# A change to a kernel

A Trainium2 kernel in raw Bass. Each change is traced through the code before it is run; then its result is given, and at the end why.

## The inputs

From the reference program:

~~~python
D_MODEL = 1024
BATCH = 1
SEQ = 256
DEPTH = 2
CHUNK = 64
Q_BLOCK = 128
D_FF = 2816
EPS = 1e-6
MLA_HEADS = 8
MLA_NOPE = 64
MLA_ROPE = 32
MLA_QK = MLA_NOPE + MLA_ROPE
MLA_V = 64
Q_LORA = 256
KV_LORA = 128
ROPE_BASE = 10000.0
RWKV_HEADS = 8
RWKV_HEAD = 64
RWKV_W = RWKV_HEADS * RWKV_HEAD
DECAY_LORA = 64
A_LORA = 64
GATE_LORA = 160
GN_EPS = 64e-5
MLA_W = MLA_HEADS * MLA_V
MIX_W = MLA_W + RWKV_W
MLA_IN = Q_LORA + KV_LORA + MLA_ROPE
RWKV_SIZES = (RWKV_W, DECAY_LORA, RWKV_W, RWKV_W, A_LORA, GATE_LORA)
RWKV_IN = sum(RWKV_SIZES)
N_IN = MLA_IN + RWKV_IN
kernel_name = 'hybrid_mla_rwkv7_macaron_encoder'
f32 = jnp.float32
_drawn_inputs = setup_inputs
def setup_inputs(seed: int = 0) -> dict:
    key = jax.random.key(seed)
    ks = jax.random.split(key, 40)
    cnt = [0]
    L = DEPTH
    def nxt():
        kk = ks[cnt[0]]
        cnt[0] += 1
        return kk
    def nrm(shape, scale):
        return jax.random.normal(nxt(), shape, jnp.float32) * scale
    def gain(shape):
        return 1.0 + nrm(shape, 0.05)
    def unif(shape, lo, hi):
        return jax.random.uniform(nxt(), shape, jnp.float32, lo, hi)
    return {
        'x': nrm((BATCH, SEQ, D_MODEL), 1.0),
        'ffn1_norm': gain((L, D_MODEL)),
        'ffn1_w_gate': nrm((L, D_MODEL, D_FF), D_MODEL ** -0.5),
        'ffn1_w_up': nrm((L, D_MODEL, D_FF), D_MODEL ** -0.5),
        'ffn1_w_down': nrm((L, D_FF, D_MODEL), D_FF ** -0.5),
        'mix_norm': gain((L, D_MODEL)),
        'w_in': nrm((L, D_MODEL, N_IN), D_MODEL ** -0.5),
        'q_lat_norm': gain((L, Q_LORA)),
        'w_q_up': nrm((L, Q_LORA, MLA_HEADS * MLA_QK), Q_LORA ** -0.5),
        'kv_lat_norm': gain((L, KV_LORA)),
        'w_kv_up': nrm((L, KV_LORA, MLA_HEADS * (MLA_NOPE + MLA_V)), KV_LORA ** -0.5),
        'q_norm': gain((L, MLA_QK)),
        'k_norm': gain((L, MLA_QK)),
        'shift_mu': unif((L, RWKV_IN), 0.0, 1.0),
        'w0': unif((L, RWKV_W), -4.0, 0.0),
        'w2': nrm((L, DECAY_LORA, RWKV_W), 0.5 * DECAY_LORA ** -0.5),
        'a0': nrm((L, RWKV_W), 0.1),
        'a2': nrm((L, A_LORA, RWKV_W), A_LORA ** -0.5),
        'g2': nrm((L, GATE_LORA, RWKV_W), GATE_LORA ** -0.5),
        'k_k': 0.85 + nrm((L, RWKV_W), 0.05),
        'k_a': gain((L, RWKV_W)),
        'r_k': nrm((L, RWKV_HEADS, RWKV_HEAD), 0.1),
        'gn_gain': gain((L, RWKV_W)),
        'gn_bias': nrm((L, RWKV_W), 0.02),
        'out_norm_mla': gain((L, MLA_W)),
        'out_norm_rwkv': gain((L, RWKV_W)),
        'w_out': nrm((L, MIX_W, D_MODEL), MIX_W ** -0.5),
        'ffn2_norm': gain((L, D_MODEL)),
        'ffn2_w_gate': nrm((L, D_MODEL, D_FF), D_MODEL ** -0.5),
        'ffn2_w_up': nrm((L, D_MODEL, D_FF), D_MODEL ** -0.5),
        'ffn2_w_down': nrm((L, D_FF, D_MODEL), D_FF ** -0.5),
    }
def setup_inputs(seed=0):
    import zlib
    import numpy as np
    out = dict(_drawn_inputs(seed))
    spreads = {}
    factors = {'k_k': 2.86, 'gn_bias': 3.239, 'ffn2_norm': 2.701}
    for name, (base, spread) in spreads.items():
        noise = np.random.default_rng([zlib.crc32(name.encode()), seed]).standard_normal(out[name].shape)
        drawn = base * np.exp(spread * noise) if base else spread * noise
        out[name] = __import__('jax').numpy.asarray(drawn.astype(out[name].dtype))
    for name, factor in factors.items():
        out[name] = (out[name] * factor).astype(out[name].dtype)
    return out
~~~

## The kernel

This version passes the check below. Parts that the changes do not touch are left out, as marked.

~~~python
from contextlib import ExitStack
import numpy as np
import concourse.bass as bass
from concourse import mybir
F32 = mybir.dt.float32
F32R = mybir.dt.float32r
BF16 = mybir.dt.bfloat16
I32 = mybir.dt.int32
ALU = mybir.AluOpType
ACT = mybir.ActivationFunctionType
AX_X = mybir.AxisListType.X
P = 128
SEQ, D, DEPTH, F = 256, 1024, 2, 2816
DT, FT = D // P, F // P
H, NOPE, ROPE, DV = 8, 64, 32, 64
QK = NOPE + ROPE
QL, KVL = 256, 128
RW, HEAD, C = 512, 64, 64
NC = SEQ // C
HP = RW // P
G = NC * HP
# ... lines 22 to 29 left out
EPS, GN_EPS = 1e-6, 64e-5
DECAY = float(np.exp(-0.5))
SCALE = float(QK) ** -0.5
# ... lines 33 to 44 left out
ROW = {}
# ... lines 46 to 64 left out
    row, col = (i % C)[:, None], np.arange(C)[None, :]
# ... lines 66 to 87 left out
        self.sem, self.names, self.n = sem, names, 0
        assert len(set(names)) == len(names)
    def at(self, rnd, name):
        return rnd * len(self.names) + (self.names.index(name) + 1)
    def step(self, name):
        assert self.names[self.n % len(self.names)] == name, (name, self.names[self.n % len(self.names)])
        self.n += 1
        return 1
# ... lines 96 to 127 left out
LO, UP = slice(0, 64), slice(64, 128)
def newton(prefix):
    return [f"{prefix}_{s}" for s in ("shift", "seed") + tuple(f"{x}{i}" for i in range(3) for x in ("sq", "err", "y"))]
# ... lines 131 to 137 stand in the diff
    return [f"mask{p}", f"max{p}", f"nmax{p}"]
def pair(name):
# ... lines 140 to 174 stand in the diff
    with ExitStack() as ctx:
# ... lines 176 to 179 left out
        bank = [ctx.enter_context(nc.psum_tensor(f"bank{i}", [P, 512], F32)) for i in range(8)]
# ... lines 181 to 189 left out
        xhi = sb("xhi", [P, DT, SEQ], F32R)
        xlo = sb("xlo", [P, DT, SEQ], F32R)
# ... lines 192 to 196 left out
        root = sb("root", [P, 3, 32])
        R = sb("R", [P, SEQ])
        scaled = sb("scaled", [P, 2, SEQ])
        ymr = sb("ymr", [P, 2])
        zeros = sb("zeros", [P, 512], BF16)
        E = sb("E", [P, G, C + 1])
        stat = sb("stat", [P, 256])
# ... lines 204 to 219 left out
        rT, kT, vT, zl, ta, lc, kk, sc, einv, kmod, gT, bonus = (unit(i) for i in range(12))
        w2a2 = unit(10)[:, 0:RW]
        kf = unit(10)
# ... lines 223 to 226 left out
        b_tok, k_tok, v_tok = (tokens[:, i] for i in range(3))
        tC, pC, uC = stacks(6), stacks(7), stacks(1)
        rec = unit(3).rearrange("p (s h i) -> p s h i", s=4, h=HP)
        yT, yN, ysc = unit(6), unit(5), unit(14)
        lat = unit(14)[:, 0:768].rearrange("p (t n) -> p t n", t=3)
        lat_sq = unit(15)[:, 0:768].rearrange("p (t n) -> p t n", t=3)
        qk = soft[:].rearrange("p (s g d) -> p s g d", s=2, g=2 * H)
# ... lines 234 to 242 left out
        ymla = unit(9).rearrange("p (t n) -> p t n", t=2)
        rqs = stat[:, 40:56]
        xlat = [sb(f"xlat{i}", [P, 3, SEQ], F32R) for i in range(2)]
        scrap2 = unit(1)
# ... lines 247 to 249 left out
        def con(name):
            lo, hi = CONST[name]
            return cst[:, lo:hi]
        ident = con("ident")
        def col(name, i=0):
            return prm[:, ROW[name] + i:ROW[name] + i + 1]
# ... lines 256 to 270 left out
        mix_dve, mix_act, mix_pe = Steps(sem("mix_dve"), MIX_V), Steps(sem("mix_act"),
                                                                       MIX_A), Steps(sem("mix_pe"), MIX_P)
# ... lines 273 to 386 left out
        def _(act):
# ... lines 388 to 431 left out
            def mixing(l):
                def ahead(i):
                    name = MIX_BLOCKS[i]
                    split(mix_block(l, name), block_width(name),
                          (half_in[name], 16 * (l + 1)) if name in half_in else None)
                def mu(t):
                    i = RW_TILES.index(t) % 2
                    act.wait_ge(mix_dve.sem, mix_dve.at(l, f"pr_{t}"))
                    nc.scalar.activation(shift[:, i, 1:SEQ + 1], scaled[:, i, :], ACT.Copy,
                                         scale=col(*mu_col(t))).then_inc(mix_act.sem, mix_act.step(f"mu_{t}"))
# ... lines 442 to 475 left out
                for t in range(2):
                    ins = nc.scalar.activation(junk[:, 1, t, NOPE:QK], kpe[:, t, :], ACT.Square,
                                               accum_out=stat[:, 32 + t:33 + t])
                ins.then_inc(mix_act.sem, mix_act.step("kpsq"))
                ahead(10), mu("k2")
                act.wait_ge(mix_dve.sem, mix_dve.at(l, "lat_n"))
# ... lines 482 to 492 left out
                nc.scalar.activation(zl, zl, ACT.Identity, bias=half[:, 16:17],
                                     scale=-DECAY / 2).then_inc(mix_act.sem, mix_act.step("lw"))
                act.wait_ge(mix_dve.sem, mix_dve.at(l, "sh_k3"))
                for j in range(4):
                    ins = nc.scalar.activation(sc[:, SEQ * j:SEQ * (j + 1)], kT[:, SEQ * j:SEQ * (j + 1)], ACT.Square,
                                               scale=col("k_k", j))
                ins.then_inc(mix_act.sem, mix_act.step("kksq"))
# ... lines 500 to 507 left out
                ins.then_inc(mix_act.sem, mix_act.step("kv_e"))
                ahead(13), mu("r0")
                act.wait_ge(mix_act.sem, mix_act.at(l, "kv_e"))
# ... lines 511 to 520 left out
                act.wait_ge(mix_dve.sem, mix_dve.at(l, "lc"))
                lc_g = lc.rearrange("p (g i) -> p g i", g=G)
                nc.scalar.activation(E[:, :, 1:C + 1], lc_g, ACT.Exp).then_inc(mix_act.sem, mix_act.step("E"))
                nc.scalar.activation(einv, lc, ACT.Exp, scale=-1.0).then_inc(mix_act.sem, mix_act.step("einv"))
# ... lines 525 to 533 stand in the diff
                    ins = nc.scalar.activation(kf[:, SEQ * j:SEQ * (j + 1)], ta[:, SEQ * j:SEQ * (j + 1)], ACT.Identity,
                                               bias=half[:, 8 + j:9 + j], scale=half[:, 12 + j:13 + j])
                ins.then_inc(mix_act.sem, mix_act.step("kf"))
                ahead(19), mu("v0")
# ... lines 538 to 546 left out
                act.wait_ge(mix_dve.sem, mix_dve.at(l, "sh_g0"))
                nc.scalar.activation(lora[:, 1, :], lora[:, 1, :], ACT.Tanh, scale=0.5)
                nc.scalar.activation(lora[64:96, 2, :], lora[64:96, 2, :], ACT.Tanh,
                                     scale=0.5).then_inc(mix_act.sem, mix_act.step("gs0"))
# ... lines 551 to 556 left out
                def kept_tokens(name, dst):
                    for b in range(2):
                        act.wait_ge(mix_pe.sem, mix_pe.at(l, f"{name}_{b}"))
                        nc.scalar.activation(dst[:, 8 * b:8 * b + 8, :], bank[6 + b][:].rearrange("p (g i) -> p g i", g=8),
                                             ACT.Copy).then_inc(mix_act.sem, mix_act.step(f"{name}_{b}"))
                def kept_qk(m):
                    hq, s = m // 2, m % 2
                    for t in range(2):
                        act.wait_ge(mix_pe.sem, mix_pe.at(l, f"Q{m}_{t}"))
# ... lines 566 to 572 stand in the diff
                kept_p(2)
                kept_p(3)
                act.wait_ge(mix_dve.sem, mix_dve.at(l, "k_c"))
# ... lines 576 to 596 left out
                act.wait_ge(mix_dve.sem, mix_dve.at(l, "yc"))
                nc.scalar.activation(ysc, yT, ACT.Square).then_inc(mix_act.sem, mix_act.step("gsq"))
                kept_prob(3)
                kept_prob(4)
                kept_prob(5)
# ... lines 602 to 614 stand in the diff
                for j in range(HP):
                    nc.scalar.activation(xhi[:, 4 + j, :], yN[:, SEQ * j:SEQ * (j + 1)], ACT.Copy,
                                         scale=col("out_norm_rwkv", j)).then_inc(mix_act.sem, mix_act.step(f"yhi{4 + j}"))
                nc.scalar.activation(ysc, yN, ACT.Square).then_inc(mix_act.sem, mix_act.step("rsq"))
# ... lines 619 to 626 left out
        def _(dve):
# ... lines 628 to 634 left out
            def rsqrt(st, rnd, prefix, n, dst=None):
                v, y, t = (root[:, i, 0:n] for i in range(3))
                def did(name, ins):
                    ins.then_inc(st.sem, st.step(f"{prefix}_{name}"))
                    dve.wait_ge(st.sem, st.at(rnd, f"{prefix}_{name}"))
                did("shift", V_.tensor_scalar(t.bitcast(I32), v.bitcast(I32), 1, None, ALU.logical_shift_right))
                did("seed",
                    V_.tensor_scalar(y.bitcast(I32), t.bitcast(I32), -1.0, float(0x5F3759DF), ALU.mult,
                                     ALU.add))
                for i in range(3):
                    did(f"sq{i}", V_.tensor_tensor(t, y, y, ALU.mult))
                    did(f"err{i}", V_.scalar_tensor_tensor(t, t, -0.5, v, ALU.mult, ALU.mult))
                    did(f"y{i}", V_.scalar_tensor_tensor(dst if dst is not None and i == 2 else y, t, 1.5, y,
                                                         ALU.add, ALU.mult))
# ... lines 649 to 736 left out
            def mixing(l):
                def ahead(i):
                    split(mix_block(l, MIX_BLOCKS[i]), block_width(MIX_BLOCKS[i]))
                def tiles(v, j):
                    return v[:, SEQ * j:SEQ * (j + 1)]
# ... lines 742 to 745 left out
                def eight(v, b):
                    return v[:, 8 * b:8 * b + 8, :]
                def bank8(i):
                    return bank[i][:].rearrange("p (g i) -> p g i", g=8)
# ... lines 750 to 758 left out
                def scale(t):
                    i = RW_TILES.index(t)
                    if i >= 2:
                        dve.wait_ge(mix_dve.sem, mix_dve.at(l, f"sh_{RW_TILES[i - 2]}"))
                    dve.wait_ge(w_used, mixed(l, t))
                    V_.tensor_tensor(scaled[:, i % 2, :], bank[MIX_TILES.index(t) % 4][:, 0:SEQ], R[:],
                                     ALU.mult).then_inc(mix_dve.sem, mix_dve.step(f"pr_{t}"))
                def mixed_with_last(t):
                    i = RW_TILES.index(t)
                    dve.wait_ge(mix_act.sem, mix_act.at(l, f"mu_{t}"))
                    m = ROW[mu_col(t)[0]] + mu_col(t)[1] - ROW["mu_r"]
                    V_.scalar_tensor_tensor(dest[t], scaled[:, i % 2, :], omm[:, m:m + 1],
                                            shift[:, i % 2, 0:SEQ], ALU.mult, ALU.add).then_inc(mix_dve.sem, mix_dve.step(f"sh_{t}"))
# ... lines 772 to 807 left out
                ins.then_inc(mix_dve.sem, mix_dve.step("lat_n"))
# ... lines 809 to 813 left out
                kg, kr, km, km2 = (v.rearrange("p (t d) -> p t d", t=2) for v in (kpe_g, kpe_r, kpe_m, kpe_m2))
                V_.tensor_tensor(kg, kpe[:], qkgain[:, 1:2, :].to_broadcast((P, 2, ROPE)),
                                 ALU.mult).then_inc(mix_dve.sem, mix_dve.step("kg"))
                dve.wait_ge(mix_dve.sem, mix_dve.at(l, "kg"))
# ... lines 818 to 822 left out
                                 ALU.mult).then_inc(mix_dve.sem, mix_dve.step("kr_m"))
                dve.wait_ge(mix_dve.sem, mix_dve.at(l, "kr_m"))
                V_.tensor_tensor(kr[:, :, lo_half], km[:, :, lo_half], km2[:, :, lo_half], ALU.subtract)
                V_.tensor_tensor(kr[:, :, hi_half], km[:, :, hi_half], km2[:, :, hi_half],
                                 ALU.add).then_inc(mix_dve.sem, mix_dve.step("kr"))
                dve.wait_ge(mix_act.sem, mix_act.at(l, "lat_hi"))
# ... lines 829 to 839 stand in the diff
                    kv = bank[4 + j][:].rearrange("p (h d) -> p h d", h=4)
                    h0 = H * t + 4 * hf
# ... lines 842 to 848 stand in the diff
                dve.wait_ge(mix_dve.sem, mix_dve.at(l, "kkms"))
                rsqrt(mix_dve, l, "kk", 16)
                V_.tensor_copy(sc.rearrange("p (g i) -> p g i", g=16),
                               root[:, 1, 0:16].unsqueeze(2).to_broadcast((P, 16, 64))).then_inc(mix_dve.sem, mix_dve.step("kkw"))
# ... lines 853 to 855 left out
                for j in range(4):
                    ins = V_.scalar_tensor_tensor(tiles(kk, j), tiles(kT, j), col("k_k", j),
                                                  bank[4 + j // 2][:, SEQ * (j % 2):SEQ * (j % 2 + 1)], ALU.mult, ALU.mult)
                ins.then_inc(mix_dve.sem, mix_dve.step("kk"))
# ... lines 860 to 867 stand in the diff
                        ins = fn(c)
                    return ins
                per_chunk(lambda c: V_.scalar_tensor_tensor(grouped(AR[:, :, 0, :])[:, c], chunked(kk)[:, c],
                                                            -1.0, E_c[:, c, :, 0:C], ALU.mult,
                                                            ALU.mult)).then_inc(mix_dve.sem, mix_dve.step("a_c"))
                dve.wait_ge(mix_dve.sem, mix_dve.at(l, "kk2"))
# ... lines 874 to 884 stand in the diff
                                     ALU.mult).then_inc(mix_dve.sem, mix_dve.step(f"p1a{b}"))
                for b in range(2):
# ... lines 887 to 912 stand in the diff
                    for b in range(2):
                        dve.wait_ge(mix_pe.sem, mix_pe.at(l, f"u{k}_{b}"))
                        V_.tensor_tensor(eight(uC, b), bank8(4 + b), lev,
# ... lines 916 to 919 left out
                def kept_gram(name):
                    for b in range(2):
                        c = b + (2 if name == "gl" else 0)
                        dve.wait_ge(mix_pe.sem, mix_pe.at(l, f"{name}_{b}"))
                        V_.tensor_tensor(M2[:, 4 * c:4 * c + 4],
                                         bank[6 + b][:].rearrange("p (g s i) -> p g s i", g=4, s=2),
# ... lines 926 to 934 stand in the diff
# ... lines 935 to 942 left out
                dve.wait_ge(mix_dve.sem, mix_dve.at(l, "rqs"))
# ... lines 944 to 973 left out
                dve.wait_ge(mix_dve.sem, mix_dve.at(l, "k_c"))
# ... lines 975 to 978 left out
                dve.wait_ge(mix_act.sem, mix_act.at(l, "gs0"))
                V_.tensor_scalar(lora[:, 1, :], lora[:, 1, :], 0.5, 0.5, ALU.mult,
                                 ALU.add).then_inc(mix_dve.sem, mix_dve.step("gs0"))
# ... lines 982 to 1020 left out
                dve.wait_ge(mix_dve.sem, mix_dve.at(l, "ye1"))
                dve.wait_ge(mix_pe.sem, mix_pe.at(l, "mean"))
                for b in range(2):
                    s = slice(512 * b, 512 * (b + 1))
                    ins = V_.tensor_tensor(yT[:, s], yT[:, s], bank[4 + b][:], ALU.subtract)
# ... lines 1026 to 1031 stand in the diff
                dve.wait_ge(mix_dve.sem, mix_dve.at(l, "gv"))
# ... lines 1033 to 1059 stand in the diff
                    ins = V_.tensor_scalar(tiles(yN, j).rearrange("p (c i) -> p c i", c=NC), y_h[:, j],
                                           col("gn_gain", j), col("gn_bias", j), ALU.mult, ALU.add)
                ins.then_inc(mix_dve.sem, mix_dve.step("gg"))
                ahead(out0 + 3)
                dve.wait_ge(mix_dve.sem, mix_dve.at(l, "gg"))
                dve.wait_ge(mix_dve.sem, mix_dve.at(l, "bonus1"))
                V_.tensor_tensor(yN, yN, bonus, ALU.add).then_inc(mix_dve.sem, mix_dve.step("gb"))
                dve.wait_ge(mix_dve.sem, mix_dve.at(l, "gb"))
# ... lines 1068 to 1094 stand in the diff
                dve.wait_ge(mix_pe.sem, mix_pe.at(l, "prm1"))
# ... lines 1096 to 1103 left out
        def _(pe):
# ... lines 1105 to 1109 left out
            def turn(out, in_):
                n = in_.shape[0]
                return nc.tensor.transpose(out, in_, ident[0:n, 0:n])
# ... lines 1113 to 1139 left out
            def keep_clock(b, n):
                for _ in range(n):
                    mm(bank[b][:], zeros[:, 0:P], zeros[:], start=True, stop=True)
# ... lines 1143 to 1191 left out
            def mixing(l):
# ... lines 1193 to 1238 left out
                tile("k2")
                pe.wait_ge(small_in, l * SMALL_IN + SMALL_IN)
                pe.wait_ge(mix_act.sem, mix_act.at(l, "tanh_w"))
                pe.wait_ge(mix_dve.sem, mix_dve.at(l, "lat_n"))
# ... lines 1243 to 1250 left out
                tile("k3")
                b = blk("kvup")
                pe.wait_ge(mix_dve.sem, mix_dve.at(l, "lat_lo"))
# ... lines 1254 to 1262 left out
                tile("r0")
                pe.wait_ge(mix_act.sem, mix_act.at(l, "kv_e"))
                pe.wait_ge(mix_dve.sem, mix_dve.at(l, "kv_e"))
# ... lines 1266 to 1272 left out
                        pe.wait_ge(mix_dve.sem, mix_dve.at(l, "kkms"))
# ... lines 1274 to 1280 left out
                tile("r1")
                pe.wait_ge(mix_dve.sem, mix_dve.at(l, "kkw"))
                pe.wait_ge(mix_act.sem, mix_act.at(l, "qe1"))
                spread_heads(4).then_inc(mix_pe.sem, mix_pe.step("kkb"))
                tile("r2"), tile("r3"), tile("v0")
                pe.wait_ge(mix_dve.sem, mix_dve.at(l, "b_c"))
# ... lines 1287 to 1291 left out
                tile("v1"), tile("v2"), tile("v3")
# ... lines 1293 to 1298 left out
                tile("g0")
                eyes = con("eyes")
                for b in range(2):
                    pe.wait_ge(mix_dve.sem, mix_dve.at(l, ("pr_v3", "pr_g0")[b]))
                    for j in range(8):
                        ins = both(bank[b][:, 64 * j:64 * (j + 1)], pC[:, 8 * b + j, :], eyes, j == 0, False,
# ... lines 1305 to 1311 stand in the diff
                    for b in range(2):
                        if name in before:
                            st, what = before[name]
                            pe.wait_ge(st.sem, st.at(l, f"{what}_{b}"))
                        out = bank[6 + b]
                        if name == "br":
                            pe.wait_ge(mix_dve.sem, mix_dve.at(l, "r_c"))
                            for j in range(8):
                                ins = both(out[:, 64 * j:64 * (j + 1)], bC[:, 8 * b + j, :], AR[:, 8 * b + j, 1, :],
                                           True, True)
                        if name in ("gk", "gl"):
                            c = b + (2 if name == "gl" else 0)
                            pe.wait_ge(mix_dve.sem, mix_dve.at(l, "k_c"))
                            for h in range(HP):
                                ins = both(out[:, P * h:P * (h + 1)], kC[:, 4 * c + h, :],
                                           AR[:, 4 * c + h].rearrange("p s i -> p (s i)"), True, True)
                        if name in ("tb", "tk", "tv"):
                            if name == "tk":
                                pe.wait_ge(mix_dve.sem, mix_dve.at(l, "k_c"))
                            if name == "tv":
                                pe.wait_ge(mix_dve.sem, mix_dve.at(l, "sh_v3"))
                            for j in range(8):
                                g = 8 * b + j
                                src = {"tb": bC[:, g, :], "tk": kC[:, g, :], "tv": vT_g[:, g // HP, g % HP, :]}[name]
                                ins = both(out[:, 64 * j:64 * (j + 1)], src, eyes, True, True)
                        if name[0] == "Q":
                            hq, s = int(name[1]) // 2, int(name[1]) % 2
                            pe.wait_ge(mix_dve.sem, mix_dve.at(l, "qr"))
# ... lines 1340 to 1346 stand in the diff
                        if k == 1:
                            pe.wait_ge(mix_dve.sem, mix_dve.at(l, "p1_1"))
                        for j in range(8):
                            g = 8 * b + j
# ... lines 1351 to 1356 stand in the diff
                        pe.wait_ge(mix_dve.sem, mix_dve.at(l, f"um{k}_{b}"))
# ... lines 1358 to 1372 left out
                        pe.wait_ge(mix_act.sem, mix_act.at(l, "gT0"))
# ... lines 1374 to 1383 left out
                        pe.wait_ge(mix_act.sem, mix_act.at(l, "gT1"))
# ... lines 1385 to 1430 left out
                def turned_prob(i):
                    b, m = i // 3, i % 3
                    if i == 1:
                        pe.wait_ge(mix_dve.sem, mix_dve.at(l, "bonus0"))
# ... lines 1435 to 1442 stand in the diff
                def attended(h):
                    b, j = h // 4, h % 4
                    if j == 0:
# ... lines 1446 to 1460 stand in the diff
                    ins = mm(bank[4 + b][:], con("meanbd"), yT[:, 512 * b:512 * (b + 1)], start=True, stop=True)
                ins.then_inc(mix_pe.sem, mix_pe.step("mean"))
# ... lines 1463 to 1468 stand in the diff
                for j in range(8):
# ... lines 1470 to 1490 stand in the diff
                                    wlo[:, b.slot, s], k % 4 == 0, k % 4 == 3, skip_group_check=True)
# ... lines 1492 to 1498 left out
                pe.wait_ge(mix_dve.sem, mix_dve.at(l, "gy"))
# ... lines 1500 to 1506 left out
                ins.then_inc(mix_pe.sem, mix_pe.step("rms"))
# ... lines 1508 to 1542 left out
~~~

## The check

Each version is built for the chip and then run in the instruction-level simulator with its race detector on. The run must end, and the outputs must be finite and agree with the reference within bounds. A version can fail by a data race, a semaphore race, a deadlock, NaN or inf, wrong values, a read of memory that it has not written, or a refusal by the build. The simulator fills memory that was never written with NaN and refuses most reads of bytes that still belong to an earlier tile. The race detector takes semaphore waits and drains, with what follows from them, as order. Queue order serves between TensorE's matmuls and transposes, except in the row-tile case below; on another engine it does not order a compute instruction's write after an earlier compute instruction's read, whatever the distance. It also counts as data races, when nothing orders them, two engines on one PSUM bank and 32-partition quadrant, reads included; two matmuls from different row tiles of one tiling mode into one bank and quadrant; and two Pool instructions in which different Q7 cores both read or both write the same 16 partitions, the cores being counted from each operand's start partition. A wait on an engine's compute instruction covers its earlier compute instructions. Most reads of SBUF or PSUM bytes last written under another tensor's name are refused, padding included.

## Change 1, to the kernel above

~~~diff
--- before.py
+++ after.py
@@ -131,7 +131,7 @@
 NORM_V = [f"lo{i}" for i in range(4)] + ["ms"] + newton("norm") + ["row"]
 NORM_A = [f"hi{i}" for i in range(4)] + ["sq"]
 LV = range(1, LEVELS + 1)
-FILLS = {0: ("tb",), 1: ("tv", "br"), 2: ("tk", "gk"), 3: ("gl",), 4: ("Q0", "Q1"), 5: ("Q2", "Q3")}
+FILLS = {1: ("tv", "br"), 2: ("tk", "gk"), 3: ("gl",), 4: ("Q0", "Q1"), 5: ("Q2", "Q3")}
 def tile_steps(t, *more):
     return [f"pr_{t}", f"sh_{t}"] + list(more)
 def max_steps(p):
@@ -140,35 +140,34 @@
     return [f"{name}_{b}" for b in range(2)]
 MIX_V = (["prm1", "prm", "omm", "half_wa", "one_k", "half_k", "qkcol"] + NORM_V
          + ["pr_q0", "pr_q1", "pr_kv"] + tile_steps("gp") + tile_steps("wa", "lat_ms", *newton("lat")) + tile_steps("k0")
-         + tile_steps("k1", "lat_n") + tile_steps("k2", "kg", "kr_m", "kr", "lat_lo") + tile_steps("k3", "lc", "kv_e")
-         + tile_steps("r0", "kkms", *newton("kk"), "kkw") + tile_steps("r1", "kk", "kk2") + tile_steps("r2", "a_c", "b_c")
-         + tile_steps("r3") + tile_steps("v0", "kmod") + tile_steps("v1", "p1a0", "p1a1", "p1_0", "p1_1")
-         + tile_steps("v2", "kss", "qkms", *newton("qk"), "rqs") + tile_steps("v3", "r_c") + tile_steps("g0")
-         + ["t0_0", "t0_1"]
-         + pair("um1") + pair("tb") + ["k_c", "tc1_0"] + pair("br") + ["tc1_1"]
+         + tile_steps("k1", "lat_n") + tile_steps("k2", "kg", "kr_m", "kr", "lat_lo") + tile_steps("k3", "kv_e")
+         + tile_steps("r0", "lc", "kkms", *newton("kk"), "kkw") + tile_steps("r1", "kk", "kk2", "a_c", "b_c") + tile_steps("r2")
+         + tile_steps("r3") + tile_steps("v0", "p1a0", "p1a1", "p1_0", "p1_1") + tile_steps("v1")
+         + tile_steps("v2", "kmod") + tile_steps("v3", "r_c") + ["pr_g0", "t0_0", "t0_1", "sh_g0"]
+         + pair("um1") + ["kss", "qkms"] + newton("qk") + ["rqs", "k_c", "tc1_0"] + pair("br") + ["tc1_1"]
          + pair("um2") + ["kn", "kx", "tc2_0"] + pair("gk") + ["tc2_1", "qg"]
          + pair("um3") + pair("gl") + ["qr_m"] + pair("tc3") + ["qr"]
          + pair("um4") + ["rk", "gs0", "gs1"] + pair("tc4") + pair("um5")
          + ["x0", "u0", "s0"] + max_steps(0) + ["x1", "u1", "sa1", "s1"] + max_steps(1)
          + ["ye0", "x2", "bonus0", "bonus1", "u2"] + max_steps(2) + ["sa2", "s2", "x3", "u3"] + max_steps(3)
-         + ["ye1", "pT1", "pT2", "yc", "rinv", "gv"] + newton("gv") + ["gvw", "o", "ylo0", "ylo1", "gy", "gg", "gb", "gm", "yms"] + newton("ym")
-         + [f"ylo{4 + j}" for j in range(HP)]
+         + ["ye1", "pT1", "pT2", "yc", "rinv", "o0", "gv"] + newton("gv") + ["gvw", "o1", "ylo0", "ylo1", "gy", "ylo2", "ylo3", "gg", "gb", "gm"]
+         + [f"ylo{4 + j}" for j in range(HP)] + ["yss", "yms"] + newton("ym")
          + [f"resm{i}" for i in range(4)] + ["rms"] + newton("rms"))
 MIX_A = (NORM_A + ["lat_sq", "mu_gp", "mu_wa", "tanh_w", "mu_k0", "mu_k1", "kpe", "kpsq", "mu_k2", "lat_hi", "tz", "ta",
-                   "mu_k3", "lw", "kksq", "kv_e", "mu_r0", "ksq0", "qe0", "qe1", "E", "einv", "mu_r1", "ksq", "mu_r2",
-                   "qsq0", "mu_r3", "kf", "mu_v0", "m1_0", "m1_1", "qsq", "mu_v1", "mu_v2", "mu_v3", "mu_g0", "gs0"]
-         + pair("tv") + pair("pc1") + pair("tk") + pair("pc2") + pair("pc3")
+                   "mu_k3", "lw", "kksq", "kv_e", "mu_r0", "ksq0", "qe0", "qe1", "E", "einv", "mu_r1", "ksq", "qsq0",
+                   "mu_r2", "mu_r3", "kf", "mu_v0", "m1_0", "m1_1", "qsq", "mu_v1", "mu_v2", "mu_v3", "mu_g0", "gs0"]
+         + pair("tb") + pair("tv") + pair("pc1") + pair("tk") + pair("pc2") + pair("pc3")
          + pair("Q0") + pair("Q1") + pair("pc4") + pair("Q2") + pair("Q3") + pair("pc5")
-         + ["gT0", "ex0", "gT1", "ex1", "ex2", "pT0", "ex3", "gsq", "pT3", "pT4", "pT5", "yhi0", "yhi1", "ysq"]
+         + ["gT0", "ex0", "gT1", "ex1", "ex2", "pT0", "ex3", "gsq", "pT3", "pT4", "pT5", "yhi0", "yhi1", "ysq0", "yhi2", "yhi3", "ysq"]
          + [f"yhi{4 + j}" for j in range(HP)] + ["rsq"])
 MIX_P = (["prm1", "prm", "rb", "latss", "latb", "peT", "z", "a", "kkss", "kkb", "gb0", "gb1", "tp0", "tp1", "ti0", "ti1"]
-         + pair("tb")
          + [x for k in LV for x in [f"u{k}_0", f"u{k}_1"]
+            + (pair("tb") if k == 1 else [])
             + [y for b in range(2) for y in (pair(FILLS[k][b]) if b < len(FILLS[k]) else [])
                + ([f"t{k}_{b}"] if k < LEVELS else []) + [f"p{k}_{b}"]]]
          + ["x0", "sc0", "u0", "gup_0", "s0", "y0", "gup_1", "x1", "sc1", "u1", "s1", "y1", "bsum_0", "bsum_1", "x2", "u2", "sc2",
-            "s2", "y2", "x3", "u3", "sc3", "y3", "pT0", "pT1", "pT2", "mean", "pT3", "pT4", "pT5", "var", "pv",
-            "gvb", "yT0", "yT1", "rms", "sum0", "sum1", "sum2"])
+            "s2", "y2", "x3", "u3", "sc3", "y3", "pT0", "pT1", "pT2", "mean", "pv0", "pT3", "pT4", "pT5", "var",
+            "yT0", "pv1", "gvb", "yT1", "rms", "sum0", "sum1", "sum2"])
 def mu_col(tile):
     return {"wa": ("mu_wa", 0), "g0": ("mu_g", 0), "gp": ("mu_g2", 0)}.get(tile) or (f"mu_{tile[0]}", int(tile[1]))
 def build(nc, x, par, w, consts, out):
@@ -525,9 +524,10 @@
                 ahead(16), mu("r1")
                 act.wait_ge(mix_dve.sem, mix_dve.at(l, "kv_e"))
                 squares("ksq", 1, H, 2 * H, True)
-                ahead(17), mu("r2")
+                ahead(17)
                 act.wait_ge(mix_act.sem, mix_act.at(l, "qe1"))
                 squares("qsq0", 0, 0, H, True)
+                mu("r2")
                 ahead(18), mu("r3")
                 act.wait_ge(mix_act.sem, mix_act.at(l, "ta"))
                 for j in range(4):
@@ -566,7 +566,8 @@
                         nc.scalar.activation(qkT[s][hq][0:QK, :, P * t:P * (t + 1)],
                                              bank[6 + t][0:QK, :].rearrange("p (h n) -> p h n", h=4), ACT.Copy,
                                              scale=qkcol[0:QK, s:s + 1]).then_inc(mix_act.sem, mix_act.step(f"Q{m}_{t}"))
-                act.wait_ge(mix_dve.sem, mix_dve.at(l, "rqs"))
+                act.wait_ge(mix_act.sem, mix_act.at(l, "qsq"))
+                kept_tokens("tb", b_tok)
                 kept_tokens("tv", v_tok)
                 kept_p(1)
                 kept_tokens("tk", k_tok)
@@ -602,13 +603,13 @@
                 for i in range(2):
                     act.wait_ge(mix_pe.sem, mix_pe.at(l, f"yT{i}"))
                     for f in (2 * i, 2 * i + 1):
-                        ins = nc.scalar.activation(xhi[:, f, :], bank[2 + i][:, SEQ * (f % 2):SEQ * (f % 2 + 1)],
-                                                   ACT.Copy, scale=col("out_norm_mla", f))
-                    ins.then_inc(mix_act.sem, mix_act.step(f"yhi{i}"))
-                for t in range(2):
-                    ins = nc.scalar.activation(scrap2[:, 512 * t:512 * (t + 1)], ymla[:, t, :], ACT.Square,
-                                               accum_out=stat[:, 160 + t:161 + t])
-                ins.then_inc(mix_act.sem, mix_act.step("ysq"))
+                        nc.scalar.activation(xhi[:, f, :], bank[(2, 3, 6, 7)[f]][:, 0:SEQ],
+                                             ACT.Copy, scale=col("out_norm_mla", f)).then_inc(mix_act.sem, mix_act.step(f"yhi{f}"))
+                    for t in range(2):
+                        ins = nc.scalar.activation(scrap2[:, 512 * t + SEQ * i:512 * t + SEQ * (i + 1)],
+                                                   ymla[:, t, SEQ * i:SEQ * (i + 1)], ACT.Square,
+                                                   accum_out=stat[:, 160 + 2 * i + t:161 + 2 * i + t])
+                    ins.then_inc(mix_act.sem, mix_act.step("ysq" if i else "ysq0"))
                 out0 = MIX_BLOCKS.index("out0")
                 ahead(out0 + 3), ahead(out0 + 4), ahead(out0 + 5)
                 act.wait_ge(mix_dve.sem, mix_dve.at(l, "gm"))
@@ -829,11 +830,6 @@
                 V_.tensor_tensor(xlat[1][:], lat, xlat[0][:].bitcast(F32),
                                  ALU.subtract).then_inc(mix_dve.sem, mix_dve.step("lat_lo"))
                 scale("k3"), ahead(11), mixed_with_last("k3")
-                dve.wait_ge(mix_act.sem, mix_act.at(l, "lw"))
-                for j in range(4):
-                    ins = V_.tensor_tensor_scan(tiles(lc, j), con("reset"), tiles(zl, j), 0.0, ALU.mult, ALU.add)
-                ins.then_inc(mix_dve.sem, mix_dve.step("lc"))
-                ahead(12)
                 dve.wait_ge(w_used, mixed(l, "kvup"))
                 for j in (2, 3):
                     t, hf = j // 2, j % 2
@@ -842,7 +838,12 @@
                     V_.tensor_copy(qk[:, 1, h0:h0 + 4, 0:NOPE], kv[:, :, 0:NOPE])
                     ins = V_.tensor_copy(V[:, t, 4 * hf:4 * hf + 4, :], kv[:, :, NOPE:])
                 ins.then_inc(mix_dve.sem, mix_dve.step("kv_e"))
+                ahead(12)
                 scale("r0"), ahead(13), mixed_with_last("r0")
+                dve.wait_ge(mix_act.sem, mix_act.at(l, "lw"))
+                for j in range(4):
+                    ins = V_.tensor_tensor_scan(tiles(lc, j), con("reset"), tiles(zl, j), 0.0, ALU.mult, ALU.add)
+                ins.then_inc(mix_dve.sem, mix_dve.step("lc"))
                 dve.wait_ge(mix_pe.sem, mix_pe.at(l, "kkss"))
                 V_.tensor_scalar(root[:, 0, 0:16], bank[7][:, 0:16], 1e-24, None,
                                  ALU.max).then_inc(mix_dve.sem, mix_dve.step("kkms"))
@@ -860,8 +861,6 @@
                 dve.wait_ge(mix_dve.sem, mix_dve.at(l, "kk"))
                 dve.wait_ge(mix_act.sem, mix_act.at(l, "einv"))
                 V_.scalar_tensor_tensor(lc, ta, 1.0, kk, ALU.add, ALU.mult).then_inc(mix_dve.sem, mix_dve.step("kk2"))
-                scale("r2"), ahead(17), mixed_with_last("r2")
-                dve.wait_ge(mix_act.sem, mix_act.at(l, "einv"))
                 E_c = E[:].rearrange("p (h c) i -> p c h i", h=HP)
                 def per_chunk(fn):
                     for c in range(NC):
@@ -874,11 +873,9 @@
                 per_chunk(lambda c: V_.scalar_tensor_tensor(grouped(bC)[:, c], chunked(lc)[:, c], 0.5,
                                                             chunked(einv)[:, c], ALU.mult,
                                                             ALU.mult)).then_inc(mix_dve.sem, mix_dve.step("b_c"))
+                scale("r2"), ahead(17), mixed_with_last("r2")
                 scale("r3"), ahead(18), mixed_with_last("r3")
                 scale("v0"), ahead(19), mixed_with_last("v0")
-                dve.wait_ge(mix_act.sem, mix_act.at(l, "kf"))
-                V_.tensor_tensor(kmod, kT, kf, ALU.mult).then_inc(mix_dve.sem, mix_dve.step("kmod"))
-                scale("v1"), ahead(20), mixed_with_last("v1")
                 for b in range(2):
                     dve.wait_ge(mix_act.sem, mix_act.at(l, f"m1_{b}"))
                     V_.tensor_tensor(eight(pC, b), bank8(4 + b), con("level1T").unsqueeze(1).to_broadcast((P, 8, C)),
@@ -887,26 +884,19 @@
                     dve.wait_ge(mix_dve.sem, mix_dve.at(l, f"p1a{b}"))
                     V_.tensor_tensor(eight(pC, b), eight(pC, b), con("eyes").unsqueeze(1).to_broadcast((P, 8, C)),
                                      ALU.add).then_inc(mix_dve.sem, mix_dve.step(f"p1_{b}"))
+                scale("v1"), ahead(20), mixed_with_last("v1")
                 scale("v2"), ahead(21), mixed_with_last("v2")
-                dve.wait_ge(mix_act.sem, mix_act.at(l, "qsq"))
-                V_.tensor_tensor(stat[:, 16:32].rearrange("p (t h) -> p t h", t=2),
-                                 stat[:, 16:32].rearrange("p (t h) -> p t h", t=2),
-                                 stat[:, 32:34].unsqueeze(2).to_broadcast((P, 2, H)),
-                                 ALU.add).then_inc(mix_dve.sem, mix_dve.step("kss"))
-                dve.wait_ge(mix_dve.sem, mix_dve.at(l, "kss"))
-                V_.tensor_scalar(root[:, 0, :], stat[:, 0:32], 1.0 / QK, EPS, ALU.mult,
-                                 ALU.add).then_inc(mix_dve.sem, mix_dve.step("qkms"))
-                dve.wait_ge(mix_dve.sem, mix_dve.at(l, "qkms"))
-                rsqrt(mix_dve, l, "qk", 32)
-                V_.tensor_scalar(rqs, root[:, 1, 0:16], SCALE, None, ALU.mult).then_inc(mix_dve.sem, mix_dve.step("rqs"))
+                dve.wait_ge(mix_act.sem, mix_act.at(l, "kf"))
+                V_.tensor_tensor(kmod, kT, kf, ALU.mult).then_inc(mix_dve.sem, mix_dve.step("kmod"))
                 scale("v3"), ahead(22), mixed_with_last("v3")
                 per_chunk(lambda c: V_.tensor_tensor(grouped(AR[:, :, 1, :])[:, c], chunked(rT)[:, c],
                                                      E_c[:, c, :, 1:C + 1],
                                                      ALU.mult)).then_inc(mix_dve.sem, mix_dve.step("r_c"))
-                scale("g0"), ahead(23), mixed_with_last("g0")
+                scale("g0")
                 for b in range(2):
                     dve.wait_ge(mix_pe.sem, mix_pe.at(l, f"ti{b}"))
                     V_.tensor_copy(eight(tC, b), bank8(b)).then_inc(mix_dve.sem, mix_dve.step(f"t0_{b}"))
+                ahead(23), mixed_with_last("g0")
                 upper = con("upper").rearrange("p (s i) -> p s i", s=2)
                 def masked_u(k):
                     lev = con("level")[:, 64 * (k - 1):64 * k].unsqueeze(1).to_broadcast((P, 8, C))
@@ -926,9 +916,17 @@
                                          upper.unsqueeze(1).to_broadcast((P, 4, 2, C)),
                                          ALU.mult).then_inc(mix_dve.sem, mix_dve.step(f"{name}_{b}"))
                 masked_u(1)
-                for b in range(2):
-                    dve.wait_ge(mix_pe.sem, mix_pe.at(l, f"tb_{b}"))
-                    V_.tensor_copy(eight(b_tok, b), bank8(6 + b)).then_inc(mix_dve.sem, mix_dve.step(f"tb_{b}"))
+                dve.wait_ge(mix_act.sem, mix_act.at(l, "qsq"))
+                V_.tensor_tensor(stat[:, 16:32].rearrange("p (t h) -> p t h", t=2),
+                                 stat[:, 16:32].rearrange("p (t h) -> p t h", t=2),
+                                 stat[:, 32:34].unsqueeze(2).to_broadcast((P, 2, H)),
+                                 ALU.add).then_inc(mix_dve.sem, mix_dve.step("kss"))
+                dve.wait_ge(mix_dve.sem, mix_dve.at(l, "kss"))
+                V_.tensor_scalar(root[:, 0, :], stat[:, 0:32], 1.0 / QK, EPS, ALU.mult,
+                                 ALU.add).then_inc(mix_dve.sem, mix_dve.step("qkms"))
+                dve.wait_ge(mix_dve.sem, mix_dve.at(l, "qkms"))
+                rsqrt(mix_dve, l, "qk", 32)
+                V_.tensor_scalar(rqs, root[:, 1, 0:16], SCALE, None, ALU.mult).then_inc(mix_dve.sem, mix_dve.step("rqs"))
                 dve.wait_ge(mix_dve.sem, mix_dve.at(l, "kmod"))
                 per_chunk(lambda c: V_.tensor_tensor(grouped(kC)[:, c], chunked(kmod)[:, c],
                                                      chunked(einv)[:, c], ALU.mult)).then_inc(mix_dve.sem, mix_dve.step("k_c"))
@@ -1026,6 +1024,18 @@
                 ins.then_inc(mix_dve.sem, mix_dve.step("yc"))
                 dve.wait_ge(mix_act.sem, mix_act.at(l, "ex3"))
                 V_.reciprocal(stat[:, 144:160], stat[:, 128:144]).then_inc(mix_dve.sem, mix_dve.step("rinv"))
+                dve.wait_ge(mix_dve.sem, mix_dve.at(l, "rinv"))
+                rinv = stat[:, 144:160].rearrange("p (b t j) -> p b t j", b=4, t=2)
+                def normalised(i):
+                    dve.wait_ge(mix_pe.sem, mix_pe.at(l, f"pv{i}"))
+                    for t in range(2):
+                        s = slice(SEQ * i, SEQ * (i + 1))
+                        ins = V_.tensor_tensor(ymla[:, t, s].rearrange("p (b j d) -> p b j d", b=2, j=2),
+                                               bank[t][:, s].rearrange("p (b j d) -> p b j d", b=2, j=2),
+                                               rinv[:, 2 * i:2 * i + 2, t, :].unsqueeze(3).to_broadcast((P, 2, 2, DV)),
+                                               ALU.mult)
+                    ins.then_inc(mix_dve.sem, mix_dve.step(f"o{i}"))
+                normalised(0)
                 dve.wait_ge(mix_pe.sem, mix_pe.at(l, "var"))
                 V_.tensor_scalar(root[:, 0, 0:16], bank[4][:, 0:16], GN_EPS, None,
                                  ALU.add).then_inc(mix_dve.sem, mix_dve.step("gv"))
@@ -1033,27 +1043,20 @@
                 rsqrt(mix_dve, l, "gv", 16)
                 V_.tensor_copy(sc.rearrange("p (g i) -> p g i", g=16),
                                root[:, 1, 0:16].unsqueeze(2).to_broadcast((P, 16, 64))).then_inc(mix_dve.sem, mix_dve.step("gvw"))
-                dve.wait_ge(mix_dve.sem, mix_dve.at(l, "rinv"))
-                dve.wait_ge(mix_pe.sem, mix_pe.at(l, "pv"))
-                rinv = stat[:, 144:160].rearrange("p (b t j) -> p b t j", b=4, t=2)
-                for t in range(2):
-                    ins = V_.tensor_tensor(ymla[:, t, :].rearrange("p (b j d) -> p b j d", b=4, j=2),
-                                           bank[t][:].rearrange("p (b j d) -> p b j d", b=4, j=2),
-                                           rinv[:, :, t, :].unsqueeze(3).to_broadcast((P, 4, 2, DV)), ALU.mult)
-                ins.then_inc(mix_dve.sem, mix_dve.step("o"))
+                normalised(1)
                 out0 = MIX_BLOCKS.index("out0")
-                for i in range(2):
-                    dve.wait_ge(mix_act.sem, mix_act.at(l, f"yhi{i}"))
-                    for f in (2 * i, 2 * i + 1):
-                        ins = V_.scalar_tensor_tensor(xlo[:, f, :], bank[2 + i][:, SEQ * (f % 2):SEQ * (f % 2 + 1)],
-                                                      col("out_norm_mla", f), xhi[:, f, :].bitcast(F32), ALU.mult,
-                                                      ALU.subtract)
-                    ins.then_inc(mix_dve.sem, mix_dve.step(f"ylo{i}"))
+                def low_part(f):
+                    dve.wait_ge(mix_act.sem, mix_act.at(l, f"yhi{f}"))
+                    V_.scalar_tensor_tensor(xlo[:, f, :], bank[(2, 3, 6, 7)[f]][:, 0:SEQ],
+                                            col("out_norm_mla", f), xhi[:, f, :].bitcast(F32), ALU.mult,
+                                            ALU.subtract).then_inc(mix_dve.sem, mix_dve.step(f"ylo{f}"))
+                low_part(0), low_part(1)
                 dve.wait_ge(mix_pe.sem, mix_pe.at(l, "gvb"))
                 for b in range(2):
                     s = slice(512 * b, 512 * (b + 1))
                     ins = V_.tensor_tensor(yT[:, s], yT[:, s], bank[4 + b][:], ALU.mult)
                 ins.then_inc(mix_dve.sem, mix_dve.step("gy"))
+                low_part(2), low_part(3)
                 dve.wait_ge(mix_dve.sem, mix_dve.at(l, "gy"))
                 y_h = yT.rearrange("p (c h i) -> p h c i", c=NC, h=HP)
                 for j in range(HP):
@@ -1068,27 +1071,30 @@
                 dve.wait_ge(mix_act.sem, mix_act.at(l, "gT1"))
                 V_.tensor_tensor(yN, yN, gT, ALU.mult).then_inc(mix_dve.sem, mix_dve.step("gm"))
                 ahead(out0 + 4)
-                dve.wait_ge(mix_act.sem, mix_act.at(l, "ysq"))
-                V_.tensor_scalar(root[:, 0, 0:2], stat[:, 160:162], 1.0 / (H * DV), EPS, ALU.mult,
-                                 ALU.add).then_inc(mix_dve.sem, mix_dve.step("yms"))
-                dve.wait_ge(mix_dve.sem, mix_dve.at(l, "yms"))
-                rsqrt(mix_dve, l, "ym", 2, ymr[:])
                 for j in range(HP):
                     dve.wait_ge(mix_act.sem, mix_act.at(l, f"yhi{4 + j}"))
                     V_.scalar_tensor_tensor(xlo[:, 4 + j, :], tiles(yN, j), col("out_norm_rwkv", j),
                                             xhi[:, 4 + j, :].bitcast(F32), ALU.mult,
                                             ALU.subtract).then_inc(mix_dve.sem, mix_dve.step(f"ylo{4 + j}"))
                 ahead(out0 + 5)
+                dve.wait_ge(mix_act.sem, mix_act.at(l, "ysq"))
+                V_.tensor_tensor(root[:, 2, 0:2], stat[:, 160:162], stat[:, 162:164],
+                                 ALU.add).then_inc(mix_dve.sem, mix_dve.step("yss"))
+                dve.wait_ge(mix_dve.sem, mix_dve.at(l, "yss"))
+                V_.tensor_scalar(root[:, 0, 0:2], root[:, 2, 0:2], 1.0 / (H * DV), EPS, ALU.mult,
+                                 ALU.add).then_inc(mix_dve.sem, mix_dve.step("yms"))
+                dve.wait_ge(mix_dve.sem, mix_dve.at(l, "yms"))
+                rsqrt(mix_dve, l, "ym", 2, ymr[:])
                 dve.wait_ge(w_used, mixed(l, "out3"))
                 for i in range(4):
                     V_.scalar_tensor_tensor(x_quarter(i), bank[i][:], ymr[:, i % 2:i % 2 + 1], x_quarter(i), ALU.mult,
                                             ALU.add).then_inc(mix_dve.sem, mix_dve.step(f"resm{i}"))
+                ahead(out0 + 6)
                 dve.wait_ge(mix_pe.sem, mix_pe.at(l, "rms"))
                 V_.tensor_scalar(root[:, 0, 0:2], bank[0][:, 0:2], 1.0 / RW, EPS, ALU.mult,
                                  ALU.add).then_inc(mix_dve.sem, mix_dve.step("rms"))
                 dve.wait_ge(mix_dve.sem, mix_dve.at(l, "rms"))
                 rsqrt(mix_dve, l, "rms", 2)
-                ahead(out0 + 6)
                 ahead(out0 + 7)
             dve.wait_ge(const_in, 16)
             for l in range(DEPTH):
@@ -1305,7 +1311,7 @@
                                    skip_group_check=True)
                     ins.then_inc(mix_pe.sem, mix_pe.step(f"ti{b}"))
                 vT_g = vT.rearrange("p (h c i) -> p c h i", h=HP, c=NC)
-                before = {"tv": (mix_dve, "tb"), "br": (mix_act, "tv"), "tk": (mix_dve, "br"), "gk": (mix_act, "tk"),
+                before = {"tv": (mix_act, "tb"), "br": (mix_act, "tv"), "tk": (mix_dve, "br"), "gk": (mix_act, "tk"),
                           "gl": (mix_dve, "gk"), "Q0": (mix_dve, "gl"), "Q1": (mix_act, "Q0"), "Q2": (mix_act, "Q1"),
                           "Q3": (mix_act, "Q2")}
                 def fill(name):
@@ -1340,7 +1346,6 @@
                             for j in range(4):
                                 ins = turn(out[0:QK, P * j:P * (j + 1)], qk[:, s, H * b + 4 * hq + j, :])
                         ins.then_inc(mix_pe.sem, mix_pe.step(f"{name}_{b}"))
-                fill("tb")
                 for k in LV:
                     for b in range(2):
                         pe.wait_ge(mix_dve.sem, mix_dve.at(l, f"t0_{b}" if k == 1 else f"tc{k - 1}_{b}"))
@@ -1351,6 +1356,8 @@
                             ins = both(bank[4 + b][:, 64 * j:64 * (j + 1)], M1[:, g, 0, :], tC[:, g, :], True, True)
                         ins.then_inc(mix_pe.sem, mix_pe.step(f"u{k}_{b}"))
                     last = k == LEVELS
+                    if k == 1:
+                        fill("tb")
                     for b in range(2):
                         if b < len(FILLS[k]):
                             fill(FILLS[k][b])
@@ -1435,8 +1442,8 @@
                     if i > 1:
                         st = mix_dve if i in (3, 4) else mix_act
                         pe.wait_ge(st.sem, st.at(l, f"pT{i - 2}"))
-                    if i % 3 == 0:
-                        pe.wait_ge(mix_act.sem, mix_act.at(l, f"ex{2 * b + 1}"))
+                    if i == 0:
+                        pe.wait_ge(mix_act.sem, mix_act.at(l, "ex1"))
                     for j in range(4):
                         ins = turn(bank[6 + i % 2][:, P * j:P * (j + 1)], prob[:, 4 * b + j, P * m:P * (m + 1)])
                     ins.then_inc(mix_pe.sem, mix_pe.step(f"pT{i}"))
@@ -1446,15 +1453,22 @@
                         st = mix_act if b else mix_dve
                         pe.wait_ge(st.sem, st.at(l, f"pT{3 * b + 2}"))
                         if b:
-                            pe.wait_ge(st.sem, st.at(l, "pT4"))
+                            pe.wait_ge(mix_dve.sem, mix_dve.at(l, "o0"))
                         else:
                             pe.wait_ge(mix_act.sem, mix_act.at(l, "pT0"))
                     s, n = slice(DV * h, DV * (h + 1)), slice(P * j, P * (j + 1))
                     mm(bank[0][:, s], probT[3 * b][:, n], V[:, 0, h, :], start=True, stop=True)
                     mm(bank[1][:, s], probT[3 * b + 1][:, n], V[:, 0, h, :], start=True, stop=False)
                     ins = mm(bank[1][:, s], probT[3 * b + 2][:, n], V[:, 1, h, :], start=False, stop=True)
-                    if h == H - 1:
-                        ins.then_inc(mix_pe.sem, mix_pe.step("pv"))
+                    if j == 3:
+                        ins.then_inc(mix_pe.sem, mix_pe.step(f"pv{b}"))
+                def turned_out(i):
+                    pe.wait_ge(mix_dve.sem, mix_dve.at(l, f"o{i}"))
+                    for f in (2 * i, 2 * i + 1):
+                        for t in range(2):
+                            ins = turn(bank[(2, 3, 6, 7)[f]][:, P * t:P * (t + 1)],
+                                       ymla[:, t, P * f:P * (f + 1)])
+                    ins.then_inc(mix_pe.sem, mix_pe.step(f"yT{i}"))
                 turned_prob(0), turned_prob(1), turned_prob(2)
                 pe.wait_ge(mix_dve.sem, mix_dve.at(l, "ye1"))
                 for b in range(2):
@@ -1463,6 +1477,8 @@
                 keep_clock(0, 4)
                 for h in range(4):
                     attended(h)
+                pe.wait_ge(mix_act.sem, mix_act.at(l, "ex3"))
+                keep_clock(2, 4)
                 for i in range(3, 6):
                     turned_prob(i)
                 pe.wait_ge(mix_act.sem, mix_act.at(l, "gsq"))
@@ -1470,21 +1486,16 @@
                     ins = mm(bank[4][:, 2 * j:2 * j + 2], ysc[:, P * j:P * (j + 1)], con("meanbd")[:, 0:P:64],
                              start=True, stop=True)
                 ins.then_inc(mix_pe.sem, mix_pe.step("var"))
-                keep_clock(2, 4)
+                turned_out(0)
+                keep_clock(5, 3)
                 for h in range(4, 8):
                     attended(h)
                 pe.wait_ge(mix_dve.sem, mix_dve.at(l, "gvw"))
                 spread_heads(4).then_inc(mix_pe.sem, mix_pe.step("gvb"))
-                pe.wait_ge(mix_dve.sem, mix_dve.at(l, "o"))
-                for i in range(2):
-                    for f in (2 * i, 2 * i + 1):
-                        for t in range(2):
-                            ins = turn(bank[2 + i][:, SEQ * (f % 2) + P * t:SEQ * (f % 2) + P * (t + 1)],
-                                       ymla[:, t, P * f:P * (f + 1)])
-                    ins.then_inc(mix_pe.sem, mix_pe.step(f"yT{i}"))
+                turned_out(1)
                 def output(k):
                     b = blk(f"out{k}")
-                    pe.wait_ge(mix_dve.sem, mix_dve.at(l, "ylo1" if k < 4 else f"ylo{k}"))
+                    pe.wait_ge(mix_dve.sem, mix_dve.at(l, f"ylo{max(k, 1)}"))
                     for q in range(4):
                         n, s = slice(P * (q % 2), P * (q % 2 + 1)), slice(512 * (q // 2), 512 * (q // 2 + 1))
                         ins = three(bank[4 * (k // 4) + q][:], xhi[:, k, n], xlo[:, k, n], whi[:, b.slot, s],
~~~

### Trace

1. Inventory in diff order.
- `FILLS` drops level 0. `MIX_V`, `MIX_A` and `MIX_P` are reordered and gain `o0/o1`, `ylo2/3`, `yss`, `ysq0`, `yhi2/3`, `pv0/pv1`.
- ACT: `mu("r2")` goes after `qsq0`. The wait on `rqs` becomes a wait on `qsq`, and `kept_tokens("tb", b_tok)` is added (banks 6, 7). `yhi` is per f, on banks 2, 3, 6, 7, and the squares are halved into `stat[:,160:164]`.
- DVE: `lc` goes after `sh_r0`; `a_c`/`b_c` before r2; `p1a`/`p1` before v1; `kmod` after v2; `t0` between `pr_g0` and `sh_g0`; `kss`..`rqs` after `um1`; the `tb` copies leave. `o` is split (banks 0, 1), `low_part` is per f, and `yss` is new and goes with `yms` after `ylo7`. `ahead(out0+6)` moves up.
- PE: `tb` after `u1`; `pv` and `yT` are split; `keep_clock` uses banks 2 and 5; output waits become `ylo{max(k,1)}`.

2. Do the step lists match program order, given that `step` asserts?
- DVE emits k3, kv_e, r0, lc, kkms..kkw, r1, kk, kk2, a_c, b_c, r2, r3, v0, p1a0, p1a1, p1_0, p1_1, v1, v2, kmod, v3, r_c, pr_g0, t0_0, t0_1, sh_g0, um1, kss, qkms, qk newton, rqs, k_c. `MIX_V` reads the same.
- The tail emits yc, rinv, o0, gv, newton, gvw, o1, ylo0, ylo1, gy, ylo2, ylo3, gg, gb, gm, ylo4-7, yss, yms, ym, resm, rms. It matches.
- ACT emits yhi0, yhi1, ysq0, yhi2, yhi3, ysq. PE emits mean, pv0, pT3-5, var, yT0, pv1, gvb, yT1. Both agree with their lists, and so does level 1: u1_0, u1_1, tb_0, tb_1, tv_0.

3. Can the moved `lc` deadlock? ACT issues `mu_r0` before its wait on `lc`, and DVE needs only `mu_r0` for `sh_r0` and `lw` for the scan. No cycle. The overwrite of `lc` by `kk2` still stands behind `einv`, which covers ACT's two reads of `lc`.

4. `a_c` loses its own wait on `einv`. The wait printed just above `kk2` precedes it on the same engine and covers E too. `b_c` waits on `kk2`. PE waits on `b_c` only after v0, so being early does no harm. The memory behind `AR` and `bC` is declared in lines not printed, so whether ACT's `ksq` scratch overlaps it cannot be read.

5. `p1a` writes `pC` over unit 7, which is `sc`. PE's read of `sc` is the `kkb` spread, and `kk` used its result before `b_c`; PE's queue has passed it. `m1_b` precedes each read of bank 4+b. The in-place add waits on `p1a{b}`. `kmod` reads `kT` (unit 1), later overwritten by `uC` in `um1`. DVE queue order would not settle that, but `um1_b` waits on `u1_b`, PE waited on `t0_b` for it, and `t0_b` counts past `kmod`.

6. g0: PE waits on `pr_v3` for bank 0 and `pr_g0` for bank 1, and `ti` does not need `sh_g0`. DVE copies, then finishes `sh_g0`. ACT's `mu_g0` needs only `pr_g0`. No cycle.

7. Level 1 and `tb`. PE writes banks 6+b later than before. ACT copies `tb_b`, and `tv` waits on `(mix_act, "tb")`, so a bank is not refilled before its read. ACT reaches `tb` after `gs0`, which needs `sh_g0`, emitted before `um1`. What replaces the removed `rqs` wait? ACT waits on PE `tb_0`, issued after `u1_1`, which waited on `t0_1`; all DVE work through `t0_1` is therefore earlier. That is later than where `rqs` used to stand. The instructions from `kss` to `rqs` touch `stat[:,0:56]` and `root`, which ACT's token copies do not write. `kss` waits on `qsq`, so both sums exist. `k_c` precedes `tc1_0`, and PE reaches `tk` only in level 2.

8. Split attention, PE side. `attended(0..3)` ends with `pv0`. PE waits on `ex3`, then writes bank 2, so the `ex3` wait dropped from `turned_prob(3)` is replaced. i=3 and 4 wait on DVE `pT1`, `pT2`; i=5 waits on ACT `pT3`. h=4 waits on ACT `pT5`, which covers the removed `pT4`, and on `o0`. So columns 256:512 of banks 0 and 1 are written after DVE's read of 0:256 has ended, and the bank conflict is closed.

9. Banks in `turned_out`. i=0 writes banks 2 and 3, behind `ex3`. i=1 writes 6 and 7, last read by `pT4` and `pT5`, both covered by h=4's wait. `keep_clock(5, 3)` writes bank 5; `yc` read it, ACT's `gsq` waited on `yc`, and PE waited on `gsq`. DVE's `gv` reads bank 4 only, and `gvb` follows `gvw`.

10. Do ACT and DVE meet in one bank? ACT reads 2, increments `yhi0`, then reads 3; DVE reads 2 after `yhi0` and 3 after `yhi1`. The same holds for 6 and 7. One f per bank removes the clash two f in a bank would give with separate increments. The PSUM page of the Trainium skill counts any two engines on one bank and quadrant as a collision, reads included; none is left here.

11. Cycle check: o0 needs pv0; gv needs var; o1 needs pv1, which needs o0 and `pT5`; low_part(0) needs yT0; gy needs gvb, which needs gvw; low_part(2) needs yT1, which needs o1. Every edge points backwards.

12. Shapes: `ymla[:, t, s]` has 256 columns as (2, 2, 64); `rinv[:, 2i:2i+2, t, :]` is (P, 2, 2), broadcast over 64. For i=1, b=0, j=0 it is head 4 at column 256. Correct. The accumulators are 160, 161 (i=0) and 162, 163 (i=1); `yss` adds 160+t to 162+t, the whole row sum. `root[:,2]` is read by `yms`, and the shift overwrites it only after the wait on `yms`.

13. Outputs: k=0 writes banks 0-3 after `ylo1`, which covers o1 and both reads of 2 and 3. k=2 and k=3 wait for their own low parts. k=4 writes banks 4-7 after `ylo4`, past `ylo3` and `gy`. `resm` waits on out3 and follows the ym newton.

14. Earlier writes: `ymla` (unit 9), `scrap2` (unit 1) and `xhi[:,0:2]` are now written before heads 4-7 finish. The placement of `probT`, `prob` and `V` is not printed. The printed names put only `kmod`, `kT` and `uC` in these units, all dead by then. `stat[:,162:164]` has no other printed user.

15. Weighing: counts, banks and cycles all close. The riskiest new access is heads 4-7 writing banks 0 and 1 beside DVE's `o0`, closed by `pe.wait_ge(mix_dve.sem, mix_dve.at(l, "o0"))`. What remains is a race through an unprinted alias. The forecast is a pass.

Verdict before the run: it passes the check (chance of passing: 80 in 100).

### Result

The version passed the check. It also gave the right result on a Trainium2 chip.

## Why change 1 passed

A near version failed with a data race:

~~~text
PsumBankConflict: PSUM bank conflict (core 0): PE WRITE(bank3) and the earlier DVE READ(bank3) both use PSUM bank 3, partitions 0-31, and nothing orders them: the earlier instruction is DVE instruction #478 and engine PE is only synchronized with DVE instructions through #477.
[cut]
~~~

From that version to this one:

~~~diff
--- before.py
+++ after.py
@@ -1496,5 +1496,5 @@
                 def output(k):
                     b = blk(f"out{k}")
-                    pe.wait_ge(mix_dve.sem, mix_dve.at(l, f"ylo{k}"))
+                    pe.wait_ge(mix_dve.sem, mix_dve.at(l, f"ylo{max(k, 1)}"))
                     for q in range(4):
                         n, s = slice(P * (q % 2), P * (q % 2 + 1)), slice(512 * (q // 2), 512 * (q // 2 + 1))
~~~

The tightest place is the first output product. `output(k)` for k = 0 writes `bank[4 * (k // 4) + q]`, so banks 0 to 3.

Banks 2 and 3 are read late. ACT reads each for `yhi0` and `yhi1`, then DVE reads them in `low_part(0), low_part(1)`, bank 2 for `ylo0` and bank 3 for `ylo1`. The change gives each f its own bank and its own increment; `ylo0` covers bank 2 alone, as it did before, and only `ylo1` covers bank 3.

`pe.wait_ge(mix_dve.sem, mix_dve.at(l, f"ylo{max(k, 1)}"))` makes k = 0 wait for `ylo1`. `low_part(1)` itself waited for `yhi1`, so ACT's read is ordered too. `o1`, the last DVE read of banks 0 and 1, is emitted before `ylo0`. For k = 4 the wait on `ylo4` lies past `gy`, `ylo2` and `ylo3`, which frees banks 4 to 7.

The near version waited for `ylo{k}`, hence `ylo0` at k = 0. Its message says PE writes bank 3, is synchronized through DVE instruction #477, and conflicts with #478. That fits #477 as the `ylo0` instruction and #478 as the `ylo1` one; the message gives no names, so this pairing is likely.

The deciding rule, that two engines on one bank and quadrant must be ordered, reads included, is in the message, the check and the Trainium skill's PSUM page.

The trace in hindsight. The forecast was right. Step 13 decided the case: it found that k = 0 writes banks 0-3 "after `ylo1`, which covers o1 and both reads of 2 and 3". The near version's failure is what remains when that wait is `ylo0`.

Step 15 named heads 4-7 beside `o0` as the riskiest access. That order is needed, but no run shown removes it, so its failure is not run.

Steps 4 and 14 left open aliases of `AR`, `bC`, `probT`, `prob` and `V`, whose placement is not printed. The simulator pass found no race through them.

To carry over. When the semaphore steps that follow reads of PSUM banks are split or renumbered, check every later writer: its wait, or an earlier one on its engine, must cover the last read of every bank it writes, which the step that matches its own loop index may not do.
